# A change to a kernel

A Trainium2 kernel in raw Bass. Each change is traced through the code before it is run; then its result is given, and at the end why.

## The inputs

From the reference program:

~~~python
D_MODEL = 1024
BATCH = 1
SEQ = 512
DEPTH = 2
GLA_HEADS = 4
GLA_DK = 64
GLA_DV = 128
GLA_GATE_RANK = 16
GLA_GATE_TEMP = 16.0
GLA_CHUNK = 64
NSA_HEADS = 8
NSA_KV_GROUPS = 2
NSA_HPG = NSA_HEADS // NSA_KV_GROUPS
NSA_DH = 64
NSA_CMP_BLOCK = 32
NSA_CMP_STRIDE = 16
NSA_CMP_HIDDEN = 128
NSA_SEL_BLOCK = 64
NSA_TOPN = 16
NSA_WINDOW = 512
NSA_QBLOCK = 128
NSA_BRANCHES = 3
SGU_WIDTH = 2 * D_MODEL
SGU_GROUPS = 8
SGU_CHUNK = 128
FFN_HIDDEN = 4 * D_MODEL
NORM_EPS = 1e-6
NEG_BIG = -1e30
POS_BIG = 1e30
EVEN_PROJ_SIZES = (GLA_HEADS * GLA_DK, GLA_HEADS * GLA_DK, GLA_HEADS * GLA_DV, GLA_GATE_RANK, GLA_HEADS * GLA_DV, NSA_HEADS * NSA_DH, NSA_KV_GROUPS * NSA_DH, NSA_KV_GROUPS * NSA_DH, NSA_KV_GROUPS * NSA_DH, NSA_KV_GROUPS * NSA_DH, NSA_KV_GROUPS * NSA_DH, NSA_KV_GROUPS * NSA_DH, NSA_HEADS * NSA_BRANCHES)
EVEN_PROJ_WIDTH = sum(EVEN_PROJ_SIZES)
EVEN_MIX_WIDTH = GLA_HEADS * GLA_DV + NSA_HEADS * NSA_DH
DEPTH_2 = 1
HEAD_DIM = 64
N_HEADS_B = 4
def setup_inputs(seed=0):
    out = dict(first_inputs(seed))
    for name, value in second_inputs(seed + 1).items():
        if name != "x":
            out[name + "_2"] = value
    return out
def setup_inputs(seed=0):
    import zlib
    import numpy as np
    out = dict(_drawn_inputs(seed))
    spreads = {}
    factors = {'nsa_gate_b': 4.701,
     'o_ln_g': 3.8,
     'o_ln_b': 8.0,
     'b_ada_2': 6.216,
     'norm_mix_2': 8.0,
     'norm_ffn_2': 8.0,
     'norm_final_2': 2.781}
    for name, (base, spread) in spreads.items():
        noise = np.random.default_rng([zlib.crc32(name.encode()), seed]).standard_normal(out[name].shape)
        drawn = base * np.exp(spread * noise) if base else spread * noise
        out[name] = jnp.asarray(drawn.astype(out[name].dtype))
    for name, factor in factors.items():
        out[name] = (out[name] * factor).astype(out[name].dtype)
    return out
~~~

## The kernel

This version passes the check below. Parts that the changes do not touch are left out, as marked.

~~~python
from contextlib import ExitStack
import numpy as np
import concourse.bass as bass
from concourse import mybir
F32 = mybir.dt.float32
F32R = mybir.dt.float32r
I32 = mybir.dt.int32
ALU = mybir.AluOpType
ACT = mybir.ActivationFunctionType
AX = mybir.AxisListType
P = 128
SEQ, D = 512, 1024
NT = SEQ // P
# ... lines 14 to 17 left out
HD = 64
# ... lines 19 to 64 left out
def program(nc, A, out):
# ... lines 66 to 81 left out
    with ctx:
# ... lines 83 to 86 left out
        def place(name, shape, at_kb, dt=F32):
            stack = ExitStack()
            if at_kb:
                arena[0] += 1
                stack.enter_context(nc.sbuf_tensor(f"pad{arena[0]}", [P, int(at_kb * KB_)], F32))
            t = stack.enter_context(nc.sbuf_tensor(name, shape, dt))
            stack.close()
            return t
# ... lines 95 to 101 left out
        key_parts = place("key_parts", [P, 4, SEQ], 0, F32R)
        g1_row = sb("g1_row", [P, D])
# ... lines 104 to 129 left out
        W_, M_, R_, E_, X_, Y_ = 0, 4, 20, 24, 34, 66
        work = place("work", [P, 2, SEQ], W_)
        const_rows = place("const_rows", [P, 3, P], W_)
        m = place("m", [P, NT, D], M_)
        row_gain = place("row_gain", [P, D], R_)
        x_hi = place("x_hi", [P, DK, SEQ], X_, F32R)
        x_lo = place("x_lo", [P, DK, SEQ], X_ + 16, F32R)
        h2_hi = place("h2_hi", [P, 12, SEQ], Y_, F32R)
        h2_lo = place("h2_lo", [P, 12, SEQ], Y_ + 24, F32R)
        ada_w = place("ada_w", [P, 2, 1024], Y_ + 48)
        ada_acc = place("ada_acc", [P, 2, 1024], E_)
        e_t = place("e_t", [P, 8, SEQ], Y_)
        nq_s = place("nq_s", [P, 8, SEQ], Y_ + 16, F32R)
        key_parts_y = place("key_parts_y", [P, 2, SEQ], Y_ + 32, F32R)
        x_c = place("x_c", [P, 4, SEQ], Y_ + 36)
        o_gla = place("o_gla", [P, 4, SEQ], Y_ + 36)
        g_v = place("g_v", [P, NT, 512], Y_ + 44)
        v_sw = place("v_sw", [P, NT, 4, HD], Y_ + 52)
        k_end = place("k_end", [P, 2, SEQ], Y_ + 56.25)
        k_end_t = place("k_end_t", [P, 2, P], Y_ + 60.25)
        gla_mask = place("gla_mask", [P, P], Y_ + 61.25)
        key_part_k = place("key_part_k", [P, SEQ], Y_ + 60.25, F32R)
        cmp_one = place("cmp_one", [P, NT, 32], Y_ + 61.75)
        cmp_hid = place("cmp_hid", [P, 4, 32], Y_ + 62.25)
        k_cmp = place("k_cmp", [P, 2, 32], Y_ + 62.75)
        cmp_add = place("cmp_add", [P, NT, 32], Y_ + 63)
        cmp_x = [place("cmp_x_k", [P, 2, 8, 2, CMP_N], W_), place("cmp_x_v", [P, 2, 8, 2, CMP_N], M_)]
        cmp_rows = place("cmp_rows", [P, P], M_ + 4)
        v_cmp = place("v_cmp", [P, NT, 2, HD], W_)
        gn_sum = place("gn_sum", [P, SEQ], W_ + 2)
        key_hi = [[key_parts[:, 0, :], key_parts[:, 1, :]], [key_parts[:, 2, :], key_parts[:, 3, :]]]
        key_lo = [[key_parts_y[:, 0, :], key_parts_y[:, 1, :]], [key_part_f[:, :], key_part_k[:, :]]]
        cmp_w1 = [place("cmp_w1_k", [P, 16, P], E_), place("cmp_w1_v", [P, 16, P], Y_ + 8)]
        am = place("am", [P, 2, 2, P], E_ + 8)
        cum = place("cum", [P, 2, SEQ], M_)
        t1 = place("t1", [P, 2, SEQ], M_ + 4)
        state = place("state", [P, 2, 8, P], M_ + 8)
        gn_square = place("gn_square", [P, 4, SEQ], M_ + 8)
        cmp_p = place("cmp_p", [P, 8, NT, 32], M_)
        cmp_pt = place("cmp_pt", [P, 8, P], M_ + 4)
        w_gate = place("w_gate", [P, 256], R_)
        gate_rows = place("gate_rows", [P, NG_COLS], R_ + 1)
        cmp_w2 = place("cmp_w2", [P, 2, HD], R_ + 1.5)
# ... lines 173 to 180 stand in the diff
        gla_lo = place("gla_lo", [P, 4, SEQ], X_ + 16, F32R)
        u_t = place("u_t", [P, 8, SEQ], M_)
        v_ln = place("v_ln", [P, NT, SGU], Y_ + 32)
        y_hi = place("y_hi", [P, 16, SEQ], Y_, F32R)
        y_lo = place("y_lo", [P, NT, SGU], Y_ + 32, F32R)
        w_s = place("w_s", [P, 8, P], E_)
        w_sum = place("w_sum", [P, 8, P], E_)
        w_st = place("w_st", [P, 8, P], E_ + 4)
        bn = place("bn", [P, NT, 4, 6], E_ + 8)
        mv = place("mv", [P, NT, 2], E_ + 8.75)
        b_s_row = place("b_s_row", [P, 8, P], R_)
        small_row = place("small_row", [P, P], E_ + 9)
        q_k = place("q_k", [P, 12, SEQ], Y_)
        gate_t = place("gate_t", [P, 2 * DK, SEQ], Y_)
        bias_near = place("bias_near", [P, SLOTS, 256], Y_ + 24)
        bias_far = place("bias_far", [P, 2, SLOTS, 224], Y_ + 28)
        q_kb = place("q_kb", [P, 4, SEQ], Y_ + 36)
        f_tmp = place("f_tmp", [P, SEQ], Y_ + 44)
        f_cols = place("f_cols", [P, NT, 4], Y_ + 44)
        o_rows = place("o_rows", [P, 2, P], Y_ + 46)
        f_pick = place("f_pick", [P, 4], Y_ + 47, F32R)
        v_ab = place("v_ab", [P, NT, 1024], M_)
        causal_row = place("causal_row", [P, SEQ], W_)
        f_two = place("f_two", [P, SEQ], W_ + 2, F32R)
        s_prob = place("s_prob", [P, 2, SEQ], E_)
        s_prob_t = place("s_prob_t", [P, 2, SEQ], R_)
        yt_hi = place("yt_hi", [P, 4, SEQ], Y_ + 48, F32R)
        yt_lo = place("yt_lo", [P, 4, SEQ], Y_ + 56, F32R)
        mg_hi = place("mg_hi", [P, DK, SEQ], X_, F32R)
        mg_lo = place("mg_lo", [P, DK, SEQ], X_ + 16, F32R)
        col_no = place("col_no", [P, 260], Y_ + 48, I32)
        col_f = place("col_f", [P, 260], Y_ + 50)
        dist = place("dist", [P, 2, 256], Y_ + 52)
        dist_i = place("dist_i", [P, 256], Y_ + 54, I32)
        bad = place("bad", [P, 3, 256], Y_ + 55)
        head_at = {1: (Y_ + 8, Y_ + 28, Y_ + 16, Y_ + 36), 2: (Y_, Y_ + 24, Y_ + 16, Y_ + 40),
                   3: (Y_, Y_ + 8, Y_ + 16, E_), 4: (Y_, Y_ + 24, Y_ + 16, Y_ + 40),
                   5: (Y_ + 8, Y_ + 28, Y_ + 16, Y_ + 36)}
        head_hi, head_lo = [{(p, i): place(f"head_{kind}{p}{i}", [P, TILE], at[2 * i + (kind == "lo")], F32R)
                             for p, at in head_at.items() for i in range(2)} for kind in ("hi", "lo")]
        ps = ctx.enter_context(nc.psum_tensor("ps", [P, 8, 512], F32))
# ... lines 222 to 251 left out
        n_scored, n_maxed, n_exped, n_scaled, n_turned, n_copied, n_valued, n_taken = (sem(x) for x in (
            "n_scored", "n_maxed", "n_exped", "n_scaled", "n_turned", "n_copied", "n_valued", "n_taken"))
# ... lines 254 to 280 left out
        w_g1, w_g2 = rows(A["w_ffn_in_2"][0]), rows(A["w_ffn_out_2"][0])
        def by8(t, s):
            return t[:, s, :].rearrange("p (k c) -> p k c", k=8)
        def head_by8(t, p, i):
            return t[p, i][:, :].rearrange("p (k c) -> p k c", k=8)
        def v_b(t):
            return t[:, TILE:2 * TILE + 32].rearrange("p (k c) -> p k c", k=8)
        def by4(t, s):
            return t[:, s, :].rearrange("p (k c) -> p k c", k=4)
        def by2(t, s):
            return t[:, s, :].rearrange("p (k c) -> p k c", k=2)
        PASSES = ["e_out", "f0_down0", "f0_down1", "f0_down2", "o_out", "f1_down0", "f1_down1",
                  "f1_down2", "s_out", "g_down0", "g_down1"]
        def h2_base(name):
            base = {"f0_0": 0, "f0_1": 12, "f0_2": 24, "f1_0": 32, "f1_1": 44, "f1_2": 56, "g_0": 64, "g_1": 76}
            return base[name]
        HALVED = ("e_out", "f0_down2", "o_out", "f1_down2", "s_out", "g_down1")
        def sum_done(pass_no, t):
            st = S[PASSES[pass_no]]
            if PASSES[pass_no] in HALVED:
                return st.done + st.count - 2 + ((1, 2, 3, 5) if pass_no == 10 else (1, 2, 4, 5))[t]
            return st.done + st.count - 1 + t + 1
        HEADS = {1: "f0_up0", 2: "o_u0", 3: "f1_up0", 4: "s_qk", 5: "g_up0"}
        def x_base(p, a):
            return DK + 2 * DK * (p - 1) + DK * a
        def turned_piece(p, a, k):
            bank_ = 4 * a + (S[HEADS[p]].unit + (0, 1, 0, 1, 2, 3, 2, 3)[k]) % 4
            c = (0, 0, 1, 1, 0, 0, 1, 1)[k] * 256
            return ps[:, bank_, c:c + 256]
        mixed_after = {6: (0, 1), 7: (2, 3), 8: (4,), 9: (5, 6), 10: (7, 8), 11: (9,), 12: (10, 11), 13: (12, 13),
                       14: (14,), 15: (15,)}
        m_adds = {2: 0, 3: 2, 6: 4, 7: 6}
        CONTINUED = ("f0_down1", "f0_down2", "f1_down1", "f1_down2", "g_down1")
        GOES_ON = ("f0_down0", "f0_down1", "f1_down0", "f1_down1", "g_down0")
        ada_taken_at = {(0, 1): {1: 0, 4: 1}, (1, 1): {1: 3}, (1, 2): {0: 4}}
        ada_column = {0: 0, 1: 1, 3: 2, 4: 3}
        N_UNITS_E = [(it, t, half) for it in range(4) for t in (3, 1, 2, 0) for half in range(2)]
        N_N = len(N_UNITS_E)
        DENSE_E = 2 * E_IN.index("gr0")
# ... lines 320 to 325 stand in the diff
        def r_during(u):
            return [(x, u - at) for x, at in r_first.items() if at <= u < at + DK]
        def r_finished(u):
            return [x for x, k in r_during(u) if k == DK - 1]
        S_UNITS = [(dil_, it, t, half) for dil_ in (True, False) for it in range(2) for t in range(NT) for half in range(2)]
        N_S = len(S_UNITS)
        class Filler:
            def __init__(self):
                self.units = []
                for name, kind in (("s_qkb", "turned"), ("s_vb", "straight"), ("s_gate", "turned"),
                                   ("s_upa", "up")):
                    st = S[name]
                    for i in range(st.count):
                        for f in range(st.per):
                            self.units.append((name, kind, i, f))
                self.steps = [(j, k) for j in range(len(self.units)) for k in range(self.depth(j))]
                self.first = S["s_qkb"].unit
                before, after = DK, (4, 4)
                n = len(self.steps) - before - sum(after)
                self.bounds = [0, before] + [before + n * (u + 1) // N_S for u in range(N_S)]
                for count in after:
                    self.bounds.append(self.bounds[-1] + count)
            def depth(self, j):
                return {"up": 2, "straight": 4}.get(self.units[j][1], DK)
            def during(self, phase):
                return self.steps[self.bounds[phase]:self.bounds[phase + 1]]
            def fill_of(self, pair):
                return self.during(2 * pair + 1) + self.during(2 * pair + 2)
            def ends(self, pair):
                steps = self.fill_of(pair)
                return [(j, at < len(steps) // 2) for at, (j, k) in enumerate(steps) if k == self.depth(j) - 1]
            def finished(self, phase):
                return [j for j, k in self.during(phase) if k == self.depth(j) - 1]
            def tile(self, j):
                name, kind, i, f = self.units[j]
                return S[name].first + i
            def closes(self, j):
                return j + 1 == len(self.units) or self.tile(j + 1) != self.tile(j)
            def unit(self, j):
# ... lines 365 to 376 left out
        def _(sp):
# ... lines 378 to 388 left out
            def load_listed(name, w, cols):
                for i, c in enumerate(cols):
# ... lines 391 to 408 left out
            def load_e(i):
# ... lines 410 to 416 left out
                elif name in two:
                    load(i, s, [(by8(w_raw, s)[:, :, q * P:(q + 1) * P], w_e[:, :, c:c + P])
                                for q, c in enumerate(two[name])])
# ... lines 420 to 442 left out
            for i, chunk in enumerate(E_OUT):
                n = S["e_out"].first + i
                load(n, n % 2, [(by2(w_raw, n % 2), w_eo[:, 2 * chunk:2 * chunk + 2, :])])
            sp.wait_ge(n_taken, N_N // 2)
# ... lines 447 to 490 left out
        def _(pool):
# ... lines 492 to 520 left out
            nc.gpsimd.memset(v_cmp[:, :, :, :], 0.0).then_inc(e_masks, 1)
# ... lines 522 to 526 left out
            def ada_chunk(cc):
# ... lines 528 to 538 left out
                if cc in (2, 5):
                    row_ = g1_row if cc == 2 else g2_row
# ... lines 541 to 584 left out
        def _(act):
# ... lines 586 to 720 left out
            def take_in(x):
# ... lines 722 to 740 left out
                elif name == "kc":
                    for g in range(2):
                        lo = ps[g * HD:(g + 1) * HD, bank_, :]
                        nc.scalar.activation(x_c[0:HD, 2 * f + g, :], lo, ACT.Copy)
                        o = nc.scalar.activation(x_c[HD:P, 2 * f + g, 0:SEQ - 1], lo[:, 1:SEQ], ACT.Copy)
# ... lines 746 to 759 left out
                else:
                    if f == 0:
                        act.wait_ge(bank_free, 4 + 18)
                    o = nc.scalar.activation(v_sw[:, 2 * f:2 * f + 2, :, :], src.rearrange("p (t x d) -> p t x d", t=2, x=4),
# ... lines 764 to 799 left out
            def cmp_keep(w):
                act.wait_ge(cmp_turned, w + 1)
                nc.scalar.activation(cmp_pt[:, 4 * w:4 * w + 4, :], ps[:, 7, :].rearrange("p (h q) -> p h q", h=4),
# ... lines 803 to 815 left out
            def in_between(x):
# ... lines 817 to 838 left out
                if x == 13:
# ... lines 840 to 842 left out
                    for t in range(NT):
                        r = slice(32 * t, 32 * t + 32)
                        o = nc.scalar.activation(v_cmp[r, t, :, :], ps[r, 7, 192:320].rearrange("p (g c) -> p g c", g=2), ACT.Copy)
                    o.then_inc(cmp_act, 1)
                if x == 14:
                    cmp_copy(0)
                if x == 15:
                    cmp_exp(0)
                if x == 16:
                    keep_o(7)
                    act.wait_ge(gla_oe, 8)
                    for hd in range(GLA_HEADS):
                        o = nc.scalar.activation(gn_square[:, hd, :], o_gla[:, hd, :], ACT.Square)
                    o.then_inc(gn_sq, 1)
                    cmp_exp(1)
                if x == 17:
                    cmp_keep(0)
                if x == 18:
                    cmp_keep(1)
            st = S["e_in"]
            for x in range(DENSE_E):
                if x == 1:
                    split_hi(2, 0, loaded(2), 1)
                elif x % 2 == 0 and 2 < x < 18:
                    n = x // 2 + 1
                    split_hi(n, n % 2, loaded(n), x)
                ahead_of(x)
                if x == 17:
                    split_hi(10, 0, loaded(10), 18)
                take_in(x)
                in_between(x)
            def n_stat(u):
                return att_stat[:, u % 2, :]
            def n_exp(u, z):
                it, t, half = N_UNITS_E[u]
                nk = P * (t + 1)
                act.wait_ge(n_maxed, 2 * u + z + 1)
                if u >= 2:
                    act.wait_ge(n_turned, 2 * (u - 2) + z + 1)
                nc.scalar.activation(n_prob[:, u % 2, z, 0:nk], ps[:, 2 * (u % 2) + z, 0:nk], ACT.Exp, scale=-1.0,
                                     bias=n_stat(u)[:, z:z + 1], accum_out=n_stat(u)[:, 2 + z:3 + z]).then_inc(n_exped, 1)
            def n_copy(u, z):
# ... lines 885 to 893 stand in the diff
            def gla_high(hd):
                act.wait_ge(gla_value, hd + 1)
                nc.scalar.activation(gla_hi[:, hd, :], o_gla[:, hd, :], ACT.Copy).then_inc(gla_hi_ready, 1)
            def split_hi_part(n, part):
                if part == 0:
                    act.wait_ge(w_loaded[n % 2], loaded(n))
                    act.wait_ge(mm_done, 2 * (n - 1))
                c = slice(part * TILE // 2, (part + 1) * TILE // 2)
                o = nc.scalar.activation(w_hi[:, n % 2, c], w_raw[:, n % 2, c], ACT.Copy)
                if part:
                    o.then_inc(w_hi_ready, 1)
            for u in range(2):
                n_exp(u, 0)
                n_exp(u, 1)
            take_r(DENSE_E)
            for u in range(N_N):
                n_copy(u, 0)
                n_copy(u, 1)
                if u + 2 < N_N:
                    n_exp(u + 2, 0)
                    n_exp(u + 2, 1)
                if u:
                    for x in r_finished(u - 1):
                        take_r(x)
                if u in hi_parts:
                    split_hi_part(*hi_parts[u])
            n = len(E_IN) + 1
            split_hi(n, n % 2, loaded(n), 2 * len(E_IN))
            for hd in range(GLA_HEADS):
                gla_high(hd)
            act.wait_ge(n_maxed, 2 * N_N)
            cload(g1_row[:, :], A["b_ada_2"][0, 2048:3072].partition_broadcast(P), mod_rows_loaded)
            cload(g2_row[:, :], A["b_ada_2"][0, 5120:6144].partition_broadcast(P), mod_rows_loaded)
            for i in range(1, 3):
                split_next(S["e_out"], i, i % 2, i // 2)
            post(0, 4, False, 0, 1)
            def mlp_up(l, part):
                st, base = S[f"f{l}_up{part}"], h2_base(f"f{l}_{part}")
                def turn(i, q, it):
                    if part or i > 1:
                        split_next(st, i, q, it)
                    for f in range(2):
                        unit_wait(st, i, f)
                        act.wait_ge(h2_ready, i * 2 + (base + f + 1))
                        nc.scalar.activation(work[:, f, :], ps[:, bank(st, q, f), :], ACT.Relu).then_inc(bank_free, 1)
                if part:
                    tiles(act, st, turn)
                    return
                for i in range(st.count):
                    turn(i, i % 2, i // 2)
            def mlp_layer(l, first_pass, e):
                mlp_up(l, 0)
                splits(f"f{l}_down0")
                copy_sum(first_pass)
                mlp_up(l, 1)
                splits(f"f{l}_down1")
                mlp_up(l, 2)
                splits_halved(f"f{l}_down2")
                if l == 0:
                    act.wait_ge(ada_rows, 1)
                    act.dma_start(w_s[:, :, :], A["o_w_s"][0].rearrange("g t s -> t g s")).then_inc(ws_loaded, 16)
                post(first_pass + 2, e, True, {0: 4, 1: 12}[l], {0: 2, 1: 4}[l])
            act.wait_ge(mod_rows_loaded, 48)
            nc.scalar.activation(c_col[:, :], c_col[:, :], ACT.Silu).then_inc(c_ready, 1)
            mlp_layer(0, 1, 12)
            def gelu_u(st, i, f, j):
                unit_wait(st, i, f)
                if j >= 8:
                    act.wait_ge(y_value, j - 7)
                nc.scalar.activation(u_t[:, j % 8, :], ps[:, (st.unit + 2 * i + f) % 4, :],
                                     ACT.Gelu_apprx_tanh).then_inc(bank_free, 1)
            def y_high(f):
# ... lines 966 to 1175 left out
        def _(dve):
# ... lines 1177 to 1434 left out
                if x == 16:
                    cmp_max(1)
                if x == 17:
                    cmp_scale(1)
                    keys_low(x)
                    dve.wait_ge(gn_ms, 1)
                    nc.vector.reciprocal(gn_sum[:, :], gn_sum[:, :]).then_inc(gn_rs, 1)
                if x == 19:
                    for hd in range(GLA_HEADS):
                        gn_scale(hd)
            for x in range(DENSE_E):
                if x % 2 == 0 and x:
                    n = x // 2 + 1
                    split_lo(n, n % 2)
                if 12 <= x < 16:
                    heads_low(x)
                if x == 16:
                    keys_low(x)
                in_between(x)
            def n_stat(u):
                return att_stat[:, u % 2, :]
            def n_max(u, z):
                it, t, half = N_UNITS_E[u]
                nk = P * (t + 1)
                scores = ps[:, 2 * (u % 2) + z, 0:nk]
                dve.wait_ge(n_scored, 2 * u + z + 1)
                nc.vector.tensor_tensor_reduce(
                    out=scores, in0=scores, in1=n_causal[:, SEQ - nk:SEQ], scale=-1.0, scalar=3.0e38,
                    op0=ALU.add, op1=ALU.min, accum_out=n_stat(u)[:, z:z + 1]).then_inc(n_maxed, 1)
            def n_scale(u):
                it, t, half = N_UNITS_E[u]
                hd, nk, st_ = 2 * it + half, P * (t + 1), n_stat(u)
                dve.wait_ge(n_exped, 2 * u + 2)
                chain.link(nc.vector.reciprocal(st_[:, 4:6], st_[:, 2:4]))
                for z in range(2):
                    part = n_prob[:, u % 2, z, 0:nk]
                    nc.vector.tensor_scalar(part, part, st_[:, 4 + z:5 + z], branch_gate[:, t, 3 * hd + 1 + z:3 * hd + 2 + z],
                                            ALU.mult, ALU.mult).then_inc(n_scaled, 1)
# ... lines 1473 to 1480 stand in the diff
                hd = x - DENSE_E
                if hd == 0:
                    dve.wait_ge(bank_free, 4 + DENSE_E)
                dve.wait_ge(r_tanh, hd + 1)
                nc.vector.scalar_tensor_tensor(e_t[:, 4 + hd, :], e_t[:, 4 + hd, :], 1.0, ps[:, 7, :],
                                               ALU.add, ALU.mult).then_inc(bank_free, 1)
            def gla_part(hd):
                dve.wait_ge(gla_hi_ready, hd + 1)
                nc.vector.tensor_tensor(gla_lo[:, hd, :], o_gla[:, hd, :], gla_hi[:, hd, :].bitcast(F32),
                                        ALU.subtract).then_inc(gla_ready, 1)
            def split_lo_part(n, part):
                dve.wait_ge(w_hi_ready, n + 1)
                c = slice(part * TILE // 2, (part + 1) * TILE // 2)
                o = nc.vector.tensor_tensor(w_lo[:, n % 2, c], w_raw[:, n % 2, c], w_hi[:, n % 2, c].bitcast(F32), ALU.subtract)
                if part:
                    o.then_inc(w_lo_ready, 1)
            for u in range(2):
                n_max(u, 0)
                n_max(u, 1)
            n_scale(0)
# ... lines 1501 to 1508 stand in the diff
                if u > 1:
                    for x in r_finished(u - 2):
                        gate_r(x)
                if u and u + 1 < N_N:
# ... lines 1513 to 1519 stand in the diff
                gla_part(hd)
            for i in range(1, 3):
                split_next(S["e_out"], i, i % 2)
            post(0, 4, False, 1, 1)
            def two_parts(hi, lo, src):
                chain.link(nc.vector.tensor_copy(hi, src))
                return nc.vector.tensor_tensor(lo, src, hi.bitcast(F32), ALU.subtract)
            def mlp_up(l, part):
                st = S[f"f{l}_up{part}"]
                columns = ada_taken_at.get((l, part), {})
                for i in range(st.count):
                    if part or i > 1:
                        split_next(st, i, i)
                    for f in range(2):
                        if f and i in columns:
                            ada_columns(columns[i])
                        taken(st, i, f)
                        blk = slice(i * 2 + f, i * 2 + f + 1)
                        r = work[:, f:f + 1, :]
                        chain.link(nc.vector.tensor_tensor(r, r, r, ALU.mult))
                        two_parts(h2_hi[:, blk, :], h2_lo[:, blk, :], r).then_inc(h2_ready, 1)
            def ada_columns(cc):
                j = ada_column[cc]
                dve.wait_ge(ada_spread, j + 1)
                chain.link(nc.vector.tensor_reduce(col_mod[:, j, :], ada_acc[:, 1, :].rearrange("p (k c) -> p k c", c=P),
                                                   AX.X, ALU.add))
                chain.link(nc.vector.tensor_tensor(col_mod[:, j, :], col_mod[:, j, :],
                                                   b_ada_col[:, DK * cc:DK * cc + DK], ALU.add))
                if j % 2 == 0:
                    nc.vector.tensor_copy(col_bias[:, j // 2, :], col_mod[:, j, :]).then_inc(ada_mod, 1)
                else:
                    p = 4 + j // 2
                    nc.vector.scalar_tensor_tensor(col_gain[:, p, :], col_mod[:, j, :], 1.0, col_gain[:, p, :],
                                                   ALU.add, ALU.mult).then_inc(ada_mod, 1)
            def mlp_layer(l, first_pass, e):
                mlp_up(l, 0)
                splits(f"f{l}_down0")
                mlp_up(l, 1)
# ... lines 1558 to 1687 left out
            def take_pair(pair):
                dil_, it, t, half = S_UNITS[2 * pair]
                blk, toks = (it if dil_ else 2 + it), slice(t * P, (t + 1) * P)
                src, hi, lo = ps[:, 5, P:2 * P] if dil_ else ps[:, 4, 0:P], yt_hi[:, blk, toks], yt_lo[:, blk, toks]
                if dil_:
                    src = src.rearrange("p (r i) -> p r i", r=4)
                    hi, lo = (x.rearrange("p (i r) -> p r i", r=4) for x in (hi, lo))
# ... lines 1695 to 1699 left out
                nc.vector.tensor_tensor(lo, src, hi.bitcast(F32), ALU.subtract).then_inc(a_taken, 1)
# ... lines 1701 to 1739 left out
            for pair in range(N_S // 2):
# ... lines 1741 to 1768 left out
                for at, (j, early) in enumerate(filler.ends(pair)):
                    take_up(j)
                    if pair + 1 == N_S // 2 and at in (2, 4):
                        split_half(S["s_upb"].first, at // 2 - 1)
# ... lines 1773 to 1803 left out
            for a in range(2):
                for t in (2 * a, 2 * a + 1):
                    dve.wait_ge(mm_done, sum_done(8, t))
                    dve.wait_ge(ada_rows, 1)
                    chain.link(nc.vector.tensor_tensor(m[:, t, :], bank_pair(t), g1_row[:, :], ALU.mult))
# ... lines 1809 to 1883 left out
        def _(pe):
# ... lines 1885 to 1912 left out
            def head_tile(p, st, i, a, first, between=None):
                n, toks, base = st.first + i, slice(256 * a, 256 * a + 256), x_base(p, a)
                hi, lo = head_by8(head_hi, p, i), head_by8(head_lo, p, i)
                pe.wait_ge(w_hi_ready, n + 1)
                if first:
# ... lines 1918 to 1921 left out
                    for k, f in ([(k, f) for f in range(2) for k in range(begun)] +
                                 [(k, f) for k in range(begun, DK) for f in range(2)]):
                        pe.wait_ge(x_ready, base + max(k + 1, begun + f if begun else 1))
                        o = mm3(ps[:, (st.unit + 2 * i + f) % 4, toks], hi[:, k, f * P:(f + 1) * P],
                                lo[:, k, f * P:(f + 1) * P], x_hi[:, k, toks], x_lo[:, k, toks],
# ... lines 1927 to 1930 left out
                for f in range(2):
                    dst, blk = ps[:, (st.unit + 2 * i + f) % 4, toks], slice(f * P, (f + 1) * P)
                    if a == 0:
                        pe.wait_ge(bank_free, st.unit + 2 * i + f + 1)
                    for k in range(DK):
                        nc.tensor.matmul(dst, hi[:, k, blk], x_hi[:, k, toks], start=(k == 0), stop=False)
                        nc.tensor.matmul(dst, hi[:, k, blk], x_lo[:, k, toks], start=False, stop=False)
# ... lines 1938 to 1940 left out
                for f in range(2):
                    dst, blk = ps[:, (st.unit + 2 * i + f) % 4, toks], slice(f * P, (f + 1) * P)
                    for k in range(DK):
                        o = nc.tensor.matmul(dst, lo[:, k, blk], x_hi[:, k, toks], start=False, stop=(k == DK - 1))
                    if a:
                        o.then_inc(mm_done, 1)
            def turned_tile(st, i, source=None, q=None, after=None):
                s = (st.first + (i if q is None else q)) % 2
                pe.wait_ge(w_lo_ready, i + (st.first + 1))
                hi, lo = by8(w_hi, s), by8(w_lo, s)
                for f in range(2):
# ... lines 1952 to 1954 left out
                    for k in range(DK):
                        if source is not None and f == 0:
                            pe.wait_ge(x_ready, DK * source + k + 1)
                        o = mm3(ps[:, b_, :], hi[:, k, blk], lo[:, k, blk], x_hi[:, k, :], x_lo[:, k, :],
# ... lines 1959 to 1969 left out
            def straight_tile(st, i, q):
                s = (st.first + q) % 2
                pe.wait_ge(w_lo_ready, i + (st.first + 1))
                hi, lo = by8(w_hi, s), by8(w_lo, s)
                for t in range(NT):
# ... lines 1975 to 1977 left out
                    for k in range(DK):
                        toks = slice(t * P, (t + 1) * P)
                        o = mm3(ps[:, b_, (t % 2) * 256:(t % 2) * 256 + 256], x_hi[:, k, toks], x_lo[:, k, toks],
                                hi[:, k, :], lo[:, k, :], k == 0, k == DK - 1)
                    if t % 2:
                        o.then_inc(mm_done, 1)
            def wide_tile(st, i):
                s, (j, part) = (st.first + i) % 2, divmod(i, 2)
                pe.wait_ge(w_lo_ready, st.first + i + 1)
                hi, lo = by4(w_hi, s), by4(w_lo, s)
                for t in range(NT):
                    toks = slice(t * P, (t + 1) * P)
                    if part == 0:
                        pe.wait_ge(bank_free, st.unit + 4 * j + t + 1)
                    for q in range(4):
                        k = 4 * part + q
                        o = mm3(ps[:, (st.unit + t) % 4, :], x_hi[:, k, toks], x_lo[:, k, toks], hi[:, q, :], lo[:, q, :],
# ... lines 1995 to 2033 left out
            def summed(name, pass_no, a_hi, a_lo, ready=None, base=0, by_token=False, before=None, order=(2, 3, 0, 1)):
                st = S[name]
                def part(i, t):
# ... lines 2037 to 2040 left out
                    s, toks = (st.first + i) % 2, slice(t * P, (t + 1) * P)
                    hi, lo = by2(w_hi, s), by2(w_lo, s)
                    for half in range(2):
                        for kk in range(2):
                            k, cols = i * 2 + kk, slice(half * 512, half * 512 + 512)
                            lo_part = a_lo[:, t, k * P:(k + 1) * P] if by_token else a_lo[:, k, toks]
                            o = mm3(ps[:, 2 * t + half, :], a_hi[:, k, toks], lo_part, hi[:, kk, cols], lo[:, kk, cols],
# ... lines 2048 to 2079 left out
            def dense(x, middle):
# ... lines 2081 to 2085 left out
                hi, lo = by8(w_hi, s), by8(w_lo, s)
# ... lines 2087 to 2091 left out
                elif name in ("gv0", "gv1", "vs_vw"):
                    for t in (2 * f, 2 * f + 1):
                        for k in range(DK):
                            toks = slice(t * P, (t + 1) * P)
                            o = mm3(ps[:, bank_, (t % 2) * 256:(t % 2) * 256 + 256], x_hi[:, k, toks], x_lo[:, k, toks],
                                    hi[:, k, :], lo[:, k, :], k == 0, k == DK - 1)
                        if t % 2 == 0:
                            middle(x)
                else:
                    blk = slice(f * P, (f + 1) * P)
                    for k in range(DK):
                        o = mm3(ps[:, bank_, :], hi[:, k, blk], lo[:, k, blk], x_hi[:, k, :], x_lo[:, k, :],
# ... lines 2104 to 2183 left out
            def scores_gla(v):
                b_, t = divmod(v, 4)
                toks = slice(t * P, (t + 1) * P)
# ... lines 2187 to 2189 left out
                for j in range(2):
                    r = slice(j * HD, (j + 1) * HD)
                    nc.tensor.matmul(ps[:, 3 + j, 0:P], e_t[r, 2 + b_, toks], e_t[r, b_, toks], start=True, stop=True)
            def turn_gla(v):
                b_, t = divmod(v, 4)
                toks = slice(t * P, (t + 1) * P)
                nc.tensor.transpose(ps[:, 3, P:2 * P], k_end[:, b_, toks], ident[:, :]).then_inc(gla_a, 1)
# ... lines 2197 to 2264 left out
                    cmp_hidden(x - 10)
                if x == 12:
                    cmp_turn_back()
                if x == 13:
                    cmp_keys()
                if x == 14:
                    cmp_products(0)
                if x == 16:
                    cmp_scores(1)
                if x in (17, 18):
                    cmp_turn(x - 17)
                if x == 19:
                    gn_spreads()
            def n_scores(u):
                it, t, half = N_UNITS_E[u]
                hd, g, nk, toks = 2 * it + half, it // 2, P * (t + 1), slice(t * P, (t + 1) * P)
                if u >= 2:
                    pe.wait_ge(n_exped, 2 * u - 2)
                elif u:
                    pe.wait_ge(gn_done, 1)
                else:
                    pe.wait_ge(bank_free, 4 + DENSE_E)
                for z in range(2):
                    dst = ps[:, 2 * (u % 2) + z, 0:nk]
                    nc.tensor.matmul(dst, nq_s[:, hd, toks], key_hi[z][g][:, 0:nk], start=True, stop=False)
                    nc.tensor.matmul(dst, nq_s[:, hd, toks], key_lo[z][g][:, 0:nk],
                                     start=False, stop=True).then_inc(n_scored, 1)
            def n_turn(u, z):
                it, t, half = N_UNITS_E[u]
                pe.wait_ge(n_scaled, 2 * u + z + 1)
                if u:
                    pe.wait_ge(n_copied, 2 * (u - 1) + z + 1)
                else:
                    pe.wait_ge(gn_done, 2 + 2 * z)
                for i in range(t + 1):
                    o = nc.tensor.transpose(ps[:, 4 + 2 * z, i * P:(i + 1) * P], n_prob[:, u % 2, z, i * P:(i + 1) * P], ident[:, :])
                o.then_inc(n_turned, 1)
            def n_values(pair, z):
# ... lines 2303 to 2317 stand in the diff
                i, f = divmod(x, 2)
                if k == 0:
                    pe.wait_ge(w_lo_ready, i + 1)
                    pe.wait_ge(cmp_kept, 2)
                    if x > DENSE_E:
                        pe.wait_ge(bank_free, 4 + x)
                hi, lo, blk = by8(w_hi, i % 2), by8(w_lo, i % 2), slice(f * P, (f + 1) * P)
                o = mm3(ps[:, 7, :], hi[:, k, blk], lo[:, k, blk], x_hi[:, k, :], x_lo[:, k, :], k == 0, k == DK - 1)
                if k == DK - 1:
                    o.then_inc(mm_done, 1)
            for k in range(2):
                fill_r(DENSE_E, k)
            n_scores(0)
            n_scores(1)
            for k in range(2, DK):
                fill_r(DENSE_E, k)
            def e_part(i, t):
                st = S["e_out"]
                pe.wait_ge(w_lo_ready, st.first + i + 1)
                s, toks = (st.first + i) % 2, slice(t * P, (t + 1) * P)
                hi, lo = by2(w_hi, s), by2(w_lo, s)
                src_hi, src_lo = (gla_hi, gla_lo) if E_OUT[i] < 2 else (nsa_hi, nsa_lo)
                for half in range(2):
                    for kk in range(2):
                        k, cols_ = (2 * E_OUT[i] + kk) % 4, slice(half * 512, half * 512 + 512)
                        o = mm3(ps[:, 2 * t + half, :], src_hi[:, k, toks], src_lo[:, k, toks], hi[:, kk, cols_], lo[:, kk, cols_],
                                i == 0 and kk == 0, i == 3 and kk == 1)
                return o
# ... lines 2346 to 2354 stand in the diff
                    fill_r(x, k)
            pe.wait_ge(n_taken, N_N // 4)
            pe.wait_ge(n_exped, 2 * (N_N - 1))
            pe.wait_ge(w_lo_ready, S["e_out"].first + 1)
            e_part(0, 0)
            n_values(N_N // 2 - 1, 0)
            n_values(N_N // 2 - 1, 1)
            e_part(0, 1)
            pe.wait_ge(n_taken, N_N // 2)
            pe.wait_ge(bank_free, 4 + 2 * len(E_IN))
            e_part(0, 2)
            e_part(0, 3).then_inc(mm_done, 1)
            pe.wait_ge(gla_ready, 4)
            for t in range(NT):
                o = e_part(1, t)
            o.then_inc(mm_done, 1)
            tail("e_out", e_part, 1)
            def mlp_layer(l, first_pass, frees):
                for part in range(3):
                    st = S[f"f{l}_up{part}"]
                    if part:
                        pe.wait_ge(acc_free, frees + 2 * part)
                    if part == 0:
                        head(1 if l == 0 else 3)
                    for i in range(0 if part else 2, st.count):
                        turned_tile(st, i)
                    summed(f"f{l}_down{part}", first_pass + part, h2_hi, h2_lo, h2_ready, 2 + h2_base(f"f{l}_{part}"),
                           before=2 + 2 * l)
            mlp_layer(0, 1, 0)
            def mixed(f):
                if f == 0:
                    pe.wait_ge(ln_done, 4)
                    pe.wait_ge(ws_copied, 2)
                if f >= 4:
                    pe.wait_ge(mix_evac, f - 3)
                for t in range(NT):
                    o = nc.tensor.matmul(ps[:, 4 + f % 4, t * P:(t + 1) * P], v_ln[:, t, f * P:(f + 1) * P],
                                         w_st[:, f // 2, :], start=True, stop=True)
                o.then_inc(mix_mm, 1)
# ... lines 2394 to 2416 left out
            def far_unit(x):
# ... lines 2418 to 2422 left out
                hi, lo, blk = by8(w_hi, s), by8(w_lo, s), slice(f * P, (f + 1) * P)
                for k in range(DK):
                    o = mm3(ps[:, (st.unit + 2 + x) % 4, :], hi[:, k, blk], lo[:, k, blk], x_hi[:, k, :], x_lo[:, k, :],
# ... lines 2426 to 2439 left out
            def s_scores(u):
                s = u % 2
                dil_, it, t, half = S_UNITS[u]
                r, toks = slice(half * HD, (half + 1) * HD), slice(t * P, (t + 1) * P)
# ... lines 2444 to 2447 left out
                if not dil_:
                    n, hd = P * (t + 1), 2 * it + half
                    nc.tensor.matmul(ps[:, s, 0:n], q_kb[r, it, toks], q_kb[r, 2 + it, 0:n], start=True, stop=False)
# ... lines 2451 to 2514 left out
            def fill(j, k):
# ... lines 2516 to 2524 left out
                hi, lo = by8(w_hi, s), by8(w_lo, s)
                if kind == "up":
                    if f == 0 and k == 0:
                        pe.wait_ge(a_taken, N_S // 4)
                    hi, lo, cols = by2(w_hi, s), by2(w_lo, s), slice(f * P, (f + 1) * P)
                    o = mm3(ps[:, bank_, :], hi[:, k, cols], lo[:, k, cols], yt_hi[:, k, :], yt_lo[:, k, :], k == 0, k == 1)
                elif kind == "straight":
                    hi, lo, toks = v_b(w_hi_all), v_b(w_lo_all), slice(f * P, (f + 1) * P)
                    for kk in (2 * k, 2 * k + 1):
                        o = mm3(ps[:, bank_, 0:260], x_hi[:, kk, toks], x_lo[:, kk, toks],
                                hi[:, kk, :], lo[:, kk, :], kk == 0, kk == DK - 1)
                else:
                    blk = slice(f * P, (f + 1) * P)
                    o = mm3(ps[:, bank_, :], hi[:, k, blk], lo[:, k, blk], x_hi[:, k, :], x_lo[:, k, :],
# ... lines 2539 to 2550 left out
            def pair_scores(pair):
                dil_, it, t, _ = S_UNITS[2 * pair]
                heads, toks = [(half, slice(half * HD, (half + 1) * HD)) for half in range(2)], slice(t * P, (t + 1) * P)
# ... lines 2554 to 2556 left out
                if not dil_:
                    n = P * (t + 1)
                    for s, r in heads:
                        nc.tensor.matmul(ps[:, s, 0:n], q_kb[r, it, toks], q_kb[r, 2 + it, 0:n], start=True, stop=False)
# ... lines 2561 to 2613 left out
            for name, first in (("s_upb", 2),):
# ... lines 2615 to 2617 left out
                hi, lo = by2(w_hi, s), by2(w_lo, s)
                for f in range(DK):
# ... lines 2620 to 2622 left out
                    for k in range(2):
                        o = mm3(ps[:, (st.unit + f) % 4, :], hi[:, k, cols], lo[:, k, cols],
# ... lines 2625 to 2650 left out
~~~

## The check

Each version is built for the chip and then run in the instruction-level simulator with its race detector on. The run must end, and the outputs must be finite and agree with the reference within bounds. A version can fail by a data race, a semaphore race, a deadlock, NaN or inf, wrong values, a read of memory that it has not written, or a refusal by the build. The simulator fills memory that was never written with NaN and refuses most reads of bytes that still belong to an earlier tile.

## Change 1, to the kernel above

~~~diff
--- before.py
+++ after.py
@@ -173,8 +173,8 @@
         keep = place("keep", [P, SEQ], R_ + 2)
         n_causal = place("n_causal", [P, SEQ], R_ + 2)
         n_prob = place("n_prob", [P, 2, 2, SEQ], E_)
-        n_prob_t = [place("n_prob_t0", [P, 2, SEQ], M_ + 8), place("n_prob_t1", [P, 2, SEQ], M_ + 12),
-                    place("n_prob_t2", [P, 2, SEQ], Y_ + 56.25)]
+        n_prob_t = [[place(f"n_prob_t{i}{z}", [P, SEQ], at[z]) for z in range(2)] for i, at in enumerate((
+            (M_ + 8, M_ + 10), (M_ + 12, M_ + 14), (Y_ + 56.25, Y_ + 58.25), (M_, M_ + 2), (W_ + 2, E_ + 8)))]
         nsa_hi = place("nsa_hi", [P, 4, SEQ], Y_, F32R)
         nsa_lo = place("nsa_lo", [P, 4, SEQ], Y_ + 44, F32R)
         gla_hi = place("gla_hi", [P, 4, SEQ], X_, F32R)
@@ -320,6 +320,8 @@
         def e_unit(x):
             return {1: (1, 0), 2: (0, 1)}.get(x, divmod(x, 2))
         r_first = {DENSE_E + 1: 2, DENSE_E + 2: 12, DENSE_E + 3: 22}
+        def valued_with(pair):
+            return (pair - 1, pair) if pair else (0,)
         E_OUT = (2, 0, 1, 3)
         hi_parts = {2: (11, 0), 3: (11, 1), 11: (12, 0), 12: (12, 1)}
         lo_parts = {4: (11, 0), 5: (11, 1), 13: (12, 0), 14: (12, 1)}
@@ -885,9 +887,9 @@
                 it, t, half = N_UNITS_E[u]
                 nk = P * (t + 1)
                 act.wait_ge(n_turned, 2 * u + z + 1)
-                if u >= 3:
-                    act.wait_ge(n_valued, 2 * ((u - 3) // 2) + z + 1)
-                nc.scalar.activation(n_prob_t[u % 3][:, z, 0:nk], ps[:, 4 + 2 * z, 0:nk], ACT.Copy).then_inc(n_copied, 1)
+                if u >= 5:
+                    act.wait_ge(n_valued, 2 * ((u - 5) // 2) + z + 1)
+                nc.scalar.activation(n_prob_t[u % 5][z][:, 0:nk], ps[:, 4 + 2 * z, 0:nk], ACT.Copy).then_inc(n_copied, 1)
             def take_r(x):
                 act.wait_ge(mm_done, x + 1)
                 nc.scalar.activation(e_t[:, 4 + x - DENSE_E, :], ps[:, 7, :], ACT.Tanh, scale=0.5).then_inc(r_tanh, 1)
@@ -1473,8 +1475,9 @@
             def n_take(pair):
                 it, t, half = N_UNITS_E[2 * pair]
                 toks = slice(t * P, (t + 1) * P)
-                src, hi, lo = ps[:, 5, 0:P], nsa_hi[:, it, toks], nsa_lo[:, it, toks]
-                dve.wait_ge(n_valued, 2 * pair + 2)
+                q = pair % 2 * P
+                src, hi, lo = ps[:, 5, q:q + P], nsa_hi[:, it, toks], nsa_lo[:, it, toks]
+                dve.wait_ge(n_valued, 2 * (pair + (pair % 2 and pair < N_N // 2 - 1)) + 2)
                 chain.link(nc.vector.tensor_copy(hi, src))
                 nc.vector.tensor_tensor(lo, src, hi.bitcast(F32), ALU.subtract).then_inc(n_taken, 1)
             def gate_r(x):
@@ -1501,8 +1504,9 @@
             n_scale(1)
             gate_r(DENSE_E)
             for u in range(N_N):
-                if u % 2 == 0 and u >= 4:
-                    n_take((u - 4) // 2)
+                if u % 4 == 0 and u >= 4:
+                    for pair in valued_with((u - 4) // 2):
+                        n_take(pair)
                 if u + 2 < N_N:
                     n_max(u + 2, 0)
                     n_max(u + 2, 1)
@@ -1513,7 +1517,8 @@
                     n_scale(u + 1)
                 if u in lo_parts:
                     split_lo_part(*lo_parts[u])
-            n_take(N_N // 2 - 2)
+            for pair in valued_with(N_N // 2 - 2):
+                n_take(pair)
             n_take(N_N // 2 - 1)
             split_lo(len(E_IN) + 1, (len(E_IN) + 1) % 2)
             for hd in range(GLA_HEADS):
@@ -2303,15 +2308,16 @@
                 it, t, half = N_UNITS_E[2 * pair]
                 g = it // 2
                 pe.wait_ge(n_copied, 2 * (2 * pair + 1) + z + 1)
-                if z == 0 and pair:
+                if z == 0 and pair % 2:
                     pe.wait_ge(n_taken, pair)
+                q = pair % 2 * P
                 for i in range(t + 1):
                     for half in range(2):
-                        o = nc.tensor.matmul(ps[half * HD:(half + 1) * HD, 5, 0:P], v_sw[:, i, 2 * z + g, :],
-                                             n_prob_t[(2 * pair + half) % 3][:, z, i * P:(i + 1) * P],
+                        o = nc.tensor.matmul(ps[half * HD:(half + 1) * HD, 5, q:q + P], v_sw[:, i, 2 * z + g, :],
+                                             n_prob_t[(2 * pair + half) % 5][z][:, i * P:(i + 1) * P],
                                              start=(z == 0 and i == 0), stop=False)
                 for half in range(2 * z):
-                    o = nc.tensor.matmul(ps[half * HD:(half + 1) * HD, 5, 0:P], v_cmp[:, t, g, :], cmp_pt[:, 2 * it + half, :],
+                    o = nc.tensor.matmul(ps[half * HD:(half + 1) * HD, 5, q:q + P], v_cmp[:, t, g, :], cmp_pt[:, 2 * it + half, :],
                                          start=False, stop=True)
                 o.then_inc(n_valued, 1)
             def fill_r(x, k):
@@ -2346,9 +2352,10 @@
             for u in range(N_N):
                 if u + 2 < N_N:
                     n_scores(u + 2)
-                if u >= 3 and u % 2:
-                    n_values((u - 3) // 2, 0)
-                    n_values((u - 3) // 2, 1)
+                if u % 4 == 3:
+                    for pair in valued_with((u - 3) // 2):
+                        n_values(pair, 0)
+                        n_values(pair, 1)
                 n_turn(u, 0)
                 n_turn(u, 1)
                 for x, k in r_during(u):
~~~

### Trace

1. The hunks, in order.
 - `n_prob_t`: three 4 KB slots become five slots of two separate [P, SEQ] tiles. Four new tiles sit at `M_`, `M_ + 2`, `W_ + 2` and `E_ + 8`.
 - `valued_with(pair)` is a new helper.
 - `n_copy` (ACT): slot `u % 5`, with its reuse wait on `n_valued` moved from u-3 to u-5.
 - `n_take` (DVE): reads bank 5 at column `q` = 0 or 128 and has a new `n_valued` target.
 - DVE loop: takes in batches when `u % 4 == 0`, plus a changed tail.
 - `n_values` (PE): destination columns `q:q + P`, with the `n_taken` wait only for odd pairs.
 - PE loop: values in batches when `u % 4 == 3`.

2. Batches. N_N = 4*4*2 = 32, so there are 16 pairs. PE calls `valued_with((u - 3) // 2)` at u = 3, 7, 11, ..., 31 with argument 0, 2, 4, ..., 14. That gives (0), (1,2), (3,4), ..., (13,14), and pair 15 follows in the tail. DVE calls at u = 4, 8, ..., 28 with argument 0, 2, ..., 12, giving (0), (1,2), ..., (11,12). The tail adds (13,14), then 15. Both sides cover 0 to 15 once and in order, so every `n_valued` and `n_taken` count belongs to a fixed pair.

3. Could DVE read bank 5 while PE writes it? The Trainium skill's PSUM page says two engines in one bank and quadrant collide even at different columns, so columns 0 and 128 give no protection. Target: `2 * (pair + (pair % 2 and pair < N_N // 2 - 1)) + 2`. Pair 0: 2. Pair 1: 2*(1+1)+2 = 6, which means pairs 0, 1 and 2 are all valued. Pair 2: 6. Pair 13: 30, pair 14: 30. Pair 15: the second test is false, so 32. Each take therefore waits for its whole batch. In the other direction, the odd pair opening a batch waits `n_taken >= pair`: pair 1 needs 1, pair 3 needs 3, pair 15 needs 15. All earlier pairs have been taken before PE touches the bank again. The even pair follows its partner on PE, and its own columns were emptied before that same wait. The bank alternates strictly.

4. Does the even pair's start flag spoil the odd pair's sum? `start=(z == 0 and i == 0)` clears written-bits over the whole bank on its quadrants, but not data. Pair 1 has finished z = 0, z = 1 and its `v_cmp` products before pair 2 starts, and nothing accumulates onto pair 1 afterwards. Halves 0 and 1 write partitions 0-63 and 64-127, so their quadrants differ. The sums stay intact.

5. Slot reuse. Unit u uses slot u % 5, last used by unit u-5 in pair (u-5)//2. The wait `2 * ((u - 5) // 2) + z + 1` is the count after that pair's branch z. u = 5: pair 0, values 1 and 2. u = 7: pair 1, values 3 and 4. u = 31: pair 13, values 27 and 28. The reader uses `(2 * pair + half) % 5` and `[z]`, which matches. `n_values` waits for `n_copied` of unit 2*pair+1 at branch z, and ACT copied unit 2*pair before that under the same counter. Correct.

6. Deadlock, first trips. At PE u = 3 pair 0 needs copies of units 0 and 1, already turned. At u = 7 `n_scores(9)` needs `n_exped >= 16`, exps through unit 7. Pairs 1 and 2 then need copies through unit 5. `n_copy(5)` needs pair 0, valued at u = 3, and `n_taken >= 1` comes from DVE u = 4. DVE u = 4 waits for `n_valued` 2, which is already given. PE u = 7 then does `n_turn(7)`, which needs `n_copied` of unit 6; that one needs only pair 0. `n_copy(7)` needs pair 1, valued in this same trip before `n_turn(7)`.

7. Deadlock, middle and end. At PE u = 11, pair 3 needs `n_taken` 3, given at DVE u = 8. DVE u = 8 needs `n_valued` 6, from PE u = 7, and DVE work through u = 7, whose `n_max(9)` uses scores issued at PE u = 7 ahead of the values. `n_scale(9)` comes later in DVE trip 8 and is needed only by `n_turn(9)`. For the filler, x = 22 begins at PE u = 12 and needs `gate_r(21)`, done at DVE u = 11; x = 23 begins at u = 22 and needs DVE u = 21, past the take at u = 20 that uses PE u = 19. At u = 31, pair 13 needs 13 taken, reached at DVE u = 28. In the tail, pair 15 needs 15 taken; the DVE tail takes 13 and 14 before waiting for 32. No cycle.

8. Old tenants of the four new places. `M_`, 4 KB, exactly spans `cmp_p` (8*4*32*4 = 4096 bytes); `cmp_pt` starts at `M_ + 4` and is untouched. Is `cmp_p` still read when unit 3 writes? ACT ran `cmp_keep(1)`, with `cmp_turned >= 2`, long before `n_copy(3)`, so the transposes of `cmp_p` are behind it. `W_ + 2` holds `gn_sum`; `v_cmp`, 2 KB at `W_`, ends where it begins. `gn_sum` feeds `gn_spreads` on PE, then `gn_scale` on DVE. `n_turn(0, 1)` waits `gn_done >= 4`, and `n_copy(4)` waits a later `n_turned`, so those uses are ordered before it. The body of `gn_scale` is left out.

9. `E_ + 8` to `E_ + 10` held `am`, from the chunked attention. `n_prob` is 2*2*512*4 = 8 KB at `E_`, so it ends at `E_ + 8`. The reads of `am` precede the results that ACT takes through `keep_o(7)`, before any `n_copy`; the body of `keep_o` is left out. The new tile ends at 34 KB, where `X_` begins.

10. Next tenants. `m` covers `M_` to `M_ + 16`. SP prints `sp.wait_ge(n_taken, N_N // 2)`, meaning all 16 pairs are taken, after the `E_OUT` loads; what it loads next is left out. `ada_acc` is 8 KB at `E_`, short of the new tile. `work` covers `W_ + 2` but its printed writer is `mlp_up`, far after pair 15.

11. The tail. `n_taken >= 8` before `e_part(0, 0)` covers `it` 0 and 1, the rows of `nsa_hi` that chunk 2 reads. `e_part(0, 2)` writes banks 4 and 5 after `n_taken >= 16`, hence after the last read of bank 5.

12. Weighing. No fault followed from the printed lines. The riskiest new access is the batch sharing bank 5 between PE writes and DVE reads; the odd pair's `n_valued` target of one pair further, with `n_taken >= pair`, closes it. The remaining doubt is an unseen early writer into `M_`, `W_ + 2` or `E_ + 8`. The forecast is a pass.

Verdict before the run: it passes the check (chance of passing: 85 in 100).

### Result

The version passed the check.

## Why change 1 passed

A near version read memory that it had not written, or went out of bounds:

~~~text
RuntimeError: Attempt to read data for sbuf tensor key_parts (id: 10) accessed memory that's potentially conflicting with
  - g1_row (line 84, 
~~~

From that version to this one:

~~~diff
--- before.py
+++ after.py
@@ -174,7 +174,6 @@
         n_causal = place("n_causal", [P, SEQ], R_ + 2)
         n_prob = place("n_prob", [P, 2, 2, SEQ], E_)
-        n_prob_t = [place("n_prob_t0", [P, 2, SEQ], M_ + 8), place("n_prob_t1", [P, 2, SEQ], M_ + 12),
-                    g1_row[:, :].rearrange("p (z c) -> p z c", z=2), place("n_prob_t3", [P, 2, SEQ], M_),
-                    place("n_prob_t4", [P, 2, SEQ], Y_ + 56.25)]
+        n_prob_t = [[place(f"n_prob_t{i}{z}", [P, SEQ], at[z]) for z in range(2)] for i, at in enumerate((
+            (M_ + 8, M_ + 10), (M_ + 12, M_ + 14), (Y_ + 56.25, Y_ + 58.25), (M_, M_ + 2), (W_ + 2, E_ + 8)))]
         nsa_hi = place("nsa_hi", [P, 4, SEQ], Y_, F32R)
         nsa_lo = place("nsa_lo", [P, 4, SEQ], Y_ + 44, F32R)
@@ -891,5 +890,5 @@
                 if u >= 5:
                     act.wait_ge(n_valued, 2 * ((u - 5) // 2) + z + 1)
-                nc.scalar.activation(n_prob_t[u % 5][:, z, 0:nk], ps[:, 4 + 2 * z, 0:nk], ACT.Copy).then_inc(n_copied, 1)
+                nc.scalar.activation(n_prob_t[u % 5][z][:, 0:nk], ps[:, 4 + 2 * z, 0:nk], ACT.Copy).then_inc(n_copied, 1)
             def take_r(x):
                 act.wait_ge(mm_done, x + 1)
@@ -926,5 +925,4 @@
                 gla_high(hd)
             act.wait_ge(n_maxed, 2 * N_N)
-            act.wait_ge(n_valued, N_N - 4)
             cload(g1_row[:, :], A["b_ada_2"][0, 2048:3072].partition_broadcast(P), mod_rows_loaded)
             cload(g2_row[:, :], A["b_ada_2"][0, 5120:6144].partition_broadcast(P), mod_rows_loaded)
@@ -2317,5 +2315,5 @@
                     for half in range(2):
                         o = nc.tensor.matmul(ps[half * HD:(half + 1) * HD, 5, q:q + P], v_sw[:, i, 2 * z + g, :],
-                                             n_prob_t[(2 * pair + half) % 5][:, z, i * P:(i + 1) * P],
+                                             n_prob_t[(2 * pair + half) % 5][z][:, i * P:(i + 1) * P],
                                              start=(z == 0 and i == 0), stop=False)
                 for half in range(2 * z):
~~~

The easiest break is the address of the extra transposed-probability slots, because `place` closes its stack and later tensors reuse those bytes. `key_parts` is placed at offset 0 with no pad. `g1_row = sb("g1_row", [P, D])` follows and, as the message shows, overlaps it: 1024 × 4 = 4096 bytes, the size of `key_parts[:, 0:2, :]`.

The near version made `g1_row` slot 2, so `n_copy(2)`, with `nk` of 256, wrote over the first 256 columns of the rows that `key_hi[0][0]` and `key_hi[0][1]` name. `n_scores` still reads those for later units. The simulator refused a read of `key_parts` against `g1_row`; the reader is likely such a matmul, since the message does not name the instruction.

The passing version puts slot 2 at `(Y_ + 56.25, Y_ + 58.25)`, so the first printed write of `g1_row` is the `cload` after `act.wait_ge(n_maxed, 2 * N_N)`, when every score has been computed and read.

The other new bytes last held `cmp_p`, `gn_sum` and `am`, whose uses end before the copies. In bank 5, `dve.wait_ge(n_valued, ...)` and `pe.wait_ge(n_taken, pair)` keep writes and reads apart. The deciding rule, no read of bytes another tile has taken over, comes from the check and the message.

On a chip. No chip run of this version is shown, and a pass in the simulator leaves that open.

The trace in hindsight. The forecast was right. Steps 8 and 9 decided it by walking the old tenants of `M_`, `W_ + 2` and `E_ + 8`, which is the kind of fault the near version had; step 3 closed the shared bank 5, with targets 2, 6, 6, 30, 30 and 32 that recount. Steps 8 and 9 rested partly on the left-out bodies of `gn_scale` and `keep_o`, and step 10 on SP loads not printed. The pass settles those doubts, and step 12's unseen early writer, for the simulator. The trace had no reason to look at `g1_row`, which this change does not use as a slot.

To carry over. When a change gives a buffer more slots in a hand-placed arena, list for each new byte range every tensor that overlaps it, permanent-looking ones such as `g1_row` included, and find the last read of the old tenant before the first write.
